# Weight hi/lo split for lanes 2 and 3 of the FFN input projections: subtraction moved from the vector engine to an accumulating DMA

A Trainium2 kernel in raw Bass, reviewed for correctness before it was run.

## The reference

~~~python
import jax, jax.numpy as jnp
from jax import lax
import numpy as np
D_MODEL = 1024
BATCH = 1
SEQ = 512
DEPTH = 2
N_MIXERS = 2
MEM_LEN = 256
EPS = 1e-6
HG_HEADS = 8
HG_DIM = D_MODEL // HG_HEADS
HG_WIDTH = HG_HEADS * HG_DIM
HG_CHUNK = 64
GM_CHUNK = 128
GM_GROUPS = 8
GM_WIDTH = 2 * D_MODEL
GM_GROUP_DIM = GM_WIDTH // GM_GROUPS
XA_HEADS = 4
XA_DIM = D_MODEL // XA_HEADS
XA_WIDTH = XA_HEADS * XA_DIM
D_FF = 2816
N_HGRN = (DEPTH + 1) // 2
N_GMLP = DEPTH // 2
HG_IN = 4 * HG_WIDTH + XA_WIDTH
GM_IN = 2 * GM_WIDTH + XA_WIDTH
kernel_name = "hybrid_hgrn2_gmlp_memory_macaron"
def rmsnorm(x, g):
    xf = x.astype(jnp.float32)
    y = xf * lax.rsqrt(jnp.mean(xf * xf, axis=-1, keepdims=True) + EPS)
    return (y * g.astype(jnp.float32)).astype(x.dtype)
def layernorm(x, g, b):
    xf = x.astype(jnp.float32)
    mu = jnp.mean(xf, axis=-1, keepdims=True)
    xc = xf - mu
    y = xc * lax.rsqrt(jnp.mean(xc * xc, axis=-1, keepdims=True) + EPS)
    return (y * g.astype(jnp.float32) + b.astype(jnp.float32)).astype(x.dtype)
def swiglu_ffn(h, w_in, w_out):
    gate, up = jnp.split(h @ w_in, 2, axis=-1)
    return (jax.nn.silu(gate) * up) @ w_out
def memory_attention(zq, mem_k, mem_v):
    B, T, _ = zq.shape
    q = zq.reshape(B, T, XA_HEADS, XA_DIM)
    s = jnp.einsum('bthd,bmhd->bhtm', q, mem_k).astype(jnp.float32) * (XA_DIM ** -0.5)
    p = jax.nn.softmax(s, axis=-1).astype(mem_v.dtype)
    o = jnp.einsum('bhtm,bmhd->bthd', p, mem_v)
    return o.reshape(B, T, XA_WIDTH)
def hgrn2_recurrence(q, k, v, log_f):
    B, T, H, Dk = q.shape
    Dv = v.shape[-1]
    n = T // HG_CHUNK
    def to_chunks(a):
        return a.reshape(B, n, HG_CHUNK, H, a.shape[-1]).transpose(1, 0, 3, 2, 4)
    qc, kc, vc, lc = to_chunks(q), to_chunks(k), to_chunks(v), to_chunks(log_f)
    causal = jnp.tril(jnp.ones((HG_CHUNK, HG_CHUNK), dtype=bool))
    def step(S, inp):
        qn, kn, vn, ln = inp
        b = jnp.cumsum(ln, axis=2)
        b_last = b[:, :, -1:, :]
        q_dec = qn * jnp.exp(b)
        k_inv = kn * jnp.exp(-b)
        a = jnp.einsum('bhtk,bhsk->bhts', q_dec, k_inv)
        a = jnp.where(causal, a, 0.0)
        o = jnp.einsum('bhts,bhsv->bhtv', a, vn) + jnp.einsum('bhtk,bhkv->bhtv', q_dec, S)
        S_new = jnp.exp(b_last[:, :, 0, :])[..., None] * S + jnp.einsum(
            'bhsk,bhsv->bhkv', kn * jnp.exp(b_last - b), vn)
        return S_new, o
    S0 = jnp.zeros((B, H, Dk, Dv), jnp.float32)
    _, o = lax.scan(step, S0, (qc, kc, vc, lc))
    return o.transpose(1, 0, 3, 2, 4).reshape(B, T, H, Dv)
def hgrn2_mixer(zq, zf, zi, zg, lb, gnorm_g):
    B, T, _ = zq.shape
    shp = (B, T, HG_HEADS, HG_DIM)
    q = jax.nn.silu(zq.astype(jnp.float32)).reshape(shp)
    lbh = lb.astype(jnp.float32).reshape(HG_HEADS, HG_DIM)
    f = lbh + (1.0 - lbh) * jax.nn.sigmoid(zf.astype(jnp.float32).reshape(shp))
    k = 1.0 - f
    v = zi.astype(jnp.float32).reshape(shp)
    o = hgrn2_recurrence(q, k, v, jnp.log(f))
    o = rmsnorm(o, gnorm_g) * jax.nn.silu(zg.astype(jnp.float32).reshape(shp))
    return o.reshape(B, T, HG_WIDTH).astype(zq.dtype)
def chunked_spatial_gating(zu, zv, ln_g, ln_b, w_s, b_s):
    B, T, _ = zu.shape
    n = T // GM_CHUNK
    u = jax.nn.gelu(zu, approximate=False)
    v = layernorm(jax.nn.gelu(zv, approximate=False), ln_g, ln_b)
    vc = v.reshape(B, n, GM_CHUNK, GM_GROUPS, GM_GROUP_DIM)
    causal = jnp.tril(jnp.ones((GM_CHUNK, GM_CHUNK), dtype=bool))
    w = jnp.where(causal[None], w_s, 0.0).astype(v.dtype)
    mixed = jnp.einsum('gts,bnsgc->bntgc', w, vc) + b_s.T.astype(v.dtype)[None, None, :, :, None]
    return u * mixed.reshape(B, T, GM_WIDTH)
def setup_inputs(seed: int = 0) -> dict:
    key = jax.random.key(seed)
    ks = iter(jax.random.split(key, 32))
    def nrm(shape, scale):
        return jax.random.normal(next(ks), shape, jnp.float32) * scale
    def gain(shape):
        return 1.0 + nrm(shape, 0.05)
    return {
        "x": nrm((BATCH, SEQ, D_MODEL), 1.0),
        "mem": nrm((BATCH, MEM_LEN, D_MODEL), 1.0),
        "mem_norm": gain((D_MODEL,)),
        "lb_logits": nrm((DEPTH + 1, HG_WIDTH), 0.1),
        "ffn1_norm": gain((DEPTH, D_MODEL)),
        "ffn1_w_in": nrm((DEPTH, D_MODEL, 2 * D_FF), D_MODEL ** -0.5),
        "ffn1_w_out": nrm((DEPTH, D_FF, D_MODEL), D_FF ** -0.5),
        "mix_norm": gain((DEPTH, D_MODEL)),
        "mem_w_kv": nrm((DEPTH, D_MODEL, 2 * XA_WIDTH), D_MODEL ** -0.5),
        "hgrn_w_in": nrm((N_HGRN, D_MODEL, HG_IN), D_MODEL ** -0.5),
        "hgrn_gnorm": gain((N_HGRN, HG_DIM)),
        "hgrn_w_out": nrm((N_HGRN, HG_WIDTH + XA_WIDTH, D_MODEL), (HG_WIDTH + XA_WIDTH) ** -0.5),
        "gmlp_w_in": nrm((N_GMLP, D_MODEL, GM_IN), D_MODEL ** -0.5),
        "gmlp_ln_g": gain((N_GMLP, GM_WIDTH)),
        "gmlp_ln_b": nrm((N_GMLP, GM_WIDTH), 0.02),
        "gmlp_w_s": nrm((N_GMLP, GM_GROUPS, GM_CHUNK, GM_CHUNK), GM_CHUNK ** -0.5),
        "gmlp_b_s": 1.0 + nrm((N_GMLP, GM_GROUPS, GM_CHUNK), 0.1),
        "gmlp_w_out": nrm((N_GMLP, GM_WIDTH + XA_WIDTH, D_MODEL), (GM_WIDTH + XA_WIDTH) ** -0.5),
        "ffn2_norm": gain((DEPTH, D_MODEL)),
        "ffn2_w_in": nrm((DEPTH, D_MODEL, 2 * D_FF), D_MODEL ** -0.5),
        "ffn2_w_out": nrm((DEPTH, D_FF, D_MODEL), D_FF ** -0.5),
        "final_norm": gain((D_MODEL,)),
    }
def reference(x, mem, mem_norm, lb_logits, ffn1_norm, ffn1_w_in, ffn1_w_out, mix_norm, mem_w_kv,
              hgrn_w_in, hgrn_gnorm, hgrn_w_out, gmlp_w_in, gmlp_ln_g, gmlp_ln_b, gmlp_w_s, gmlp_b_s,
              gmlp_w_out, ffn2_norm, ffn2_w_in, ffn2_w_out, final_norm):
    B, T, _ = x.shape
    M = mem.shape[1]
    mem_n = rmsnorm(mem, mem_norm)
    lower_bounds = jnp.cumsum(jax.nn.softmax(lb_logits.astype(jnp.float32), axis=0), axis=0)
    for i in range(DEPTH):
        x = x + 0.5 * swiglu_ffn(rmsnorm(x, ffn1_norm[i]), ffn1_w_in[i], ffn1_w_out[i])
        h = rmsnorm(x, mix_norm[i])
        mk, mv = jnp.split(mem_n @ mem_w_kv[i], 2, axis=-1)
        mk = mk.reshape(B, M, XA_HEADS, XA_DIM)
        mv = mv.reshape(B, M, XA_HEADS, XA_DIM)
        j = i // N_MIXERS
        if i % N_MIXERS == 0:
            z = h @ hgrn_w_in[j]
            zq, zf, zi, zg, zx = jnp.split(z, [HG_WIDTH, 2 * HG_WIDTH, 3 * HG_WIDTH, 4 * HG_WIDTH], axis=-1)
            o_mix = hgrn2_mixer(zq, zf, zi, zg, lower_bounds[i], hgrn_gnorm[j])
            w_out = hgrn_w_out[j]
        else:
            z = h @ gmlp_w_in[j]
            zu, zv, zx = jnp.split(z, [GM_WIDTH, 2 * GM_WIDTH], axis=-1)
            o_mix = chunked_spatial_gating(zu, zv, gmlp_ln_g[j], gmlp_ln_b[j], gmlp_w_s[j], gmlp_b_s[j])
            w_out = gmlp_w_out[j]
        o_mem = memory_attention(zx, mk, mv)
        x = x + jnp.concatenate([o_mix, o_mem], axis=-1) @ w_out
        x = x + 0.5 * swiglu_ffn(rmsnorm(x, ffn2_norm[i]), ffn2_w_in[i], ffn2_w_out[i])
    return rmsnorm(x, final_norm)
_drawn_inputs = setup_inputs
def setup_inputs(seed=0):
    import zlib
    import numpy as np
    out = dict(_drawn_inputs(seed))
    spreads = {}
    factors = {'mem_norm': 8.0,
     'lb_logits': 49.357,
     'gmlp_ln_g': 18.53,
     'gmlp_ln_b': 46.871,
     'hgrn_gnorm': 5.54,
     'gmlp_b_s': 6.622,
     'ffn2_norm': 6.035}
    for name, (base, spread) in spreads.items():
        noise = np.random.default_rng([zlib.crc32(name.encode()), seed]).standard_normal(out[name].shape)
        drawn = base * np.exp(spread * noise) if base else spread * noise
        out[name] = __import__('jax').numpy.asarray(drawn.astype(out[name].dtype))
    for name, factor in factors.items():
        out[name] = (out[name] * factor).astype(out[name].dtype)
    return out
~~~

## The kernel before

This version passed the check below.

Parts that the change does not touch are left out, as marked.

~~~python
from contextlib import ExitStack
import numpy as np
import concourse.bass as bass
from concourse import mybir
from concourse.alu_op_type import AluOpType as ALU
F32 = mybir.dt.float32
F32R = mybir.dt.float32r
I32 = mybir.dt.int32
ACT = mybir.ActivationFunctionType
AX_X = mybir.AxisListType.X
P = 128
EPS = 1e-6
D = 1024
DB = D // P
T = 512
MEM = 256
MB = MEM // P
FF = 2816
FB = FF // P
HEADS = 8
CHUNK = 64
NCH = T // CHUNK
TB = T // P
GW = 2048
GB = GW // P
GROUPS = 8
XH = 4
XSCALE = 256 ** -0.5
KU = 8
LANES = 4
VECTORS = (("mem_norm", DB), ("ffn1_norm", 2 * DB), ("mix_norm", 2 * DB), ("ffn2_norm", 2 * DB),
           ("final_norm", DB), ("lb_logits", 3 * DB), ("hgrn_gnorm", 1), ("gmlp_ln_g", GB), ("gmlp_ln_b", GB))
ROWS = {}
# ... lines 34 to 37 left out
NROWS = _at
# ... lines 39 to 50 left out
def hybrid_trunk(nc, a, out):
# ... lines 52 to 58 left out
    LAST_QUAD = Phase.quad
# ... lines 60 to 66 left out
    OUT_ROWS = {"ffn_out": [(0, 0, 8), (8, 8, 8), (16, 16, FB - 16)],
                "hgrn_out": [(8, 16, 8), (0, 0, 8)],
                "gmlp_out": [(16, 16, 8), (0, 0, 8), (8, 8, 8)]}
    GAINS = [ROWS["ffn1_norm"], ROWS["mix_norm"], ROWS["ffn2_norm"],
             ROWS["ffn1_norm"] + DB, ROWS["mix_norm"] + DB, ROWS["ffn2_norm"] + DB, ROWS["final_norm"]]
    k_scratch = nc.dram_tensor("k_scratch", (32, P, MEM), F32).ap()
    v_scratch = nc.dram_tensor("v_scratch", (32, P, MEM), F32).ap()
    with ExitStack() as ctx:
        def sb(name, shape, dt=F32):
            return ctx.enter_context(nc.sbuf_tensor(name, shape, dt))
        sems = {}
        def sem(name):
            if name not in sems:
                sems[name] = ctx.enter_context(nc.semaphore(name))
            return sems[name]
        x = sb("x", [P, DB, T])
        with nc.sbuf_tensor("raw", [P, LANES, KU, P], F32) as raw:
# ... lines 84 to 96 left out
        with nc.sbuf_tensor("h_hi", [P, DB, T], F32R) as h_hi, nc.sbuf_tensor("h_lo", [P, DB, T], F32R) as h_lo:
# ... lines 98 to 100 left out
        with nc.sbuf_tensor("act_hi", [P, 24, T], F32R) as act_hi, nc.sbuf_tensor("act_lo", [P, 24, T], F32R) as act_lo:
            pass
        work = sb("work", [P, 48, T])
        acc = [ctx.enter_context(nc.psum_tensor(f"acc{i}", [P, T], F32)) for i in range(LANES)]
        mix = [ctx.enter_context(nc.psum_tensor(f"mix{i}", [P, T], F32)) for i in range(4)]
# ... lines 106 to 248 left out
        class Hgrn:
# ... lines 250 to 376 left out
            def scalar(self, act, h, j, own, mixer, finish):
                n = h - 1
                g_at = self.ph.g0 + 2 * XH + LANES * h
                if j == 0:
# ... lines 381 to 386 left out
                    if mixer:
                        act.wait_ge(acc_read, g_at)
                        act.activation(tmp[:, 3, :], tmp[:, 2, :], ACT.Exp, scale=-1.0).then_inc(sem("g_exp"), 1)
                        act.wait_ge(sem("g_exp"), n + 1)
                        act.activation(tmp[:, 3, :], tmp[:, 3, :], ACT.Identity, bias=ones[:, 0:1]).then_inc(sem("g_den"), 1)
                    if own:
                        act.wait_ge(acc_read, g_at + 1)
                        act.activation(tmp[:, 1, :], tmp[:, 0, :], ACT.Exp, scale=-1.0).then_inc(sem("q_exp"), 1)
                        act.wait_ge(sem("q_exp"), h + 1)
                        act.activation(tmp[:, 1, :], tmp[:, 1, :], ACT.Identity, bias=ones[:, 0:1]).then_inc(sem("q_den"), 1)
                    if mixer:
                        act.wait_ge(sem("v_turned"), n + 1)
                        act.activation(self.v_t, mix[3][:], ACT.Copy).then_inc(sem("v_t_ready"), 1)
                        act.wait_ge(sem("khat_turned"), n + 1)
                        act.activation(self.khat_t, mix[0][:], ACT.Copy).then_inc(sem("khat_t_ready"), 1)
                    if finish:
                        act.wait_ge(sem("o_gated"), n)
                        act.activation(act_hi[:, h - 2, :], tmp[:, 4, :], ACT.Copy).then_inc(sem("o_hi"), 1)
                if j == 2 and own:
                    act.wait_ge(acc_read, g_at + 2)
                    act.activation(tmp[:, 3, :], tmp[:, 2, :], ACT.Exp, scale=-1.0).then_inc(sem("f_exp"), 1)
                    act.wait_ge(sem("f_exp"), h + 1)
                    act.activation(tmp[:, 3, :], tmp[:, 3, :], ACT.Identity, bias=ones[:, 0:1]).then_inc(sem("f_den"), 1)
                    act.wait_ge(sem("f_ready"), h + 1)
                    act.activation(tmp[:, 2, :], tmp[:, 3, :], ACT.Ln).then_inc(sem("logf_ready"), 1)
                if j == 3:
# ... lines 413 to 417 left out
                    if own:
                        act.wait_ge(sem("b_ready"), h + 1)
                        act.activation(self.eb, self.b, ACT.Exp).then_inc(sem("eb_ready"), 1)
                        act.activation(self.enb, self.b, ACT.Exp, scale=-1.0).then_inc(sem("enb_ready"), 1)
                        act.wait_ge(sem("rest_ready"), h + 1)
                        act.activation(tmp[:, 2, :], tmp[:, 2, :], ACT.Exp).then_inc(sem("rest_exp"), 1)
            def pool(self, pool, h, j, own, mixer, finish):
# ... lines 425 to 435 left out
                if j == 2 and own:
                    pool.wait_ge(sem("f_ready"), h + 1)
                    stand_alone(pool)
                    pool.tensor_scalar(self.k, tmp[:, 3, :], -1.0, 1.0, ALU.mult, ALU.add).then_inc(sem("k_ready"), 1)
                if j == 3 and own:
                    if mixer:
# ... lines 442 to 451 left out
        class Gmlp:
# ... lines 453 to 500 left out
            def v_vector(self, dve, it, j, first=False):
                c = LANES * it + j
                if not (first and j == 0):
                    b = (j - 1) % 2
                    dve.wait_ge(unit_done, LANES * (self.ph.q0 + 2) + c)
                    if not first or j == 3:
                        dve.wait_ge(sem("v_blk_turned"), c - 2)
                    dve.tensor_tensor(tmp[:, b, :], acc[(j - 1) % LANES][:], rstd[:], ALU.mult).then_inc(acc_read, 1)
            def v_stats(self, dve, it, j):
                if j >= 2:
# ... lines 511 to 514 left out
            def v_stats_end(self, dve):
# ... lines 516 to 519 left out
                dve.tensor_scalar(self.v_rstd.rearrange("p (n z) -> p n z", z=1), self.mean_var[:, :, 1:2], EPS, None,
                                  ALU.add).then_inc(sem("v_var"), 1)
                dve.wait_ge(sem("v_std"), 1)
                dve.reciprocal(self.v_rstd, self.v_rstd).then_inc(sem("v_rstd"), 1)
            def v_scalar(self, act, it, j, first=False):
                c = LANES * it + j
                if not (first and j < 2):
                    act.wait_ge(sem("v_blk_turned"), c - 1)
                    act.activation(work[:, c - 2, :], mix[(j - 2) % 2][:], ACT.Copy).then_inc(sem("v_stored"), 1)
                if not (first and j < 1):
                    act.wait_ge(acc_read, self.ph.g0 + 2 * XH + c)
                    b = (j - 1) % 2
                    act.activation(tmp[:, b, :], tmp[:, b, :], ACT.Gelu).then_inc(sem("v_gelu"), 1)
            def u_vector(self, dve, it, j):
# ... lines 534 to 537 left out
                else:
                    dve.wait_ge(sem("v_blk_turned"), GB)
                dve.tensor_tensor(tmp[:, j % 2, :], acc[j][:], rstd[:], ALU.mult).then_inc(acc_read, 1)
            def u_scalar(self, act, it, j):
                c = LANES * it + j
# ... lines 543 to 563 left out
            def mix_vector(self, dve, bt, j):
# ... lines 565 to 569 left out
                dve.scalar_tensor_tensor(q_row[:], self.row_sums[:, g, :], vecs[:, bass.ds(ROWS["gmlp_ln_b"] + m, 1)],
                                         bs_all[:, g, :], ALU.mult, ALU.add).then_inc(sem("q_row_ready"), 1)
                dve.wait_ge(sem("q_row_ready"), m + 1)
                dve.wait_ge(sem("mixing_done"), m + 1)
                t = tmp[:, 4 + j % 2, :]
                dve.scalar_tensor_tensor(t.rearrange("p (n t) -> p n t", n=TB),
                                         mix[j % 2][:].rearrange("p (n t) -> p n t", n=TB),
                                         vecs[:, bass.ds(ROWS["gmlp_ln_g"] + m, 1)],
                                         q_row[:].rearrange("p (o t) -> p o t", o=1).to_broadcast([P, TB, P]),
                                         ALU.mult, ALU.add).then_inc(sem("mixed_ready"), 1)
            def rest_vector(self, dve, bt, j):
                m, t = LANES * bt + j, tmp[:, 4 + j % 2, :]
# ... lines 582 to 589 left out
            def mix_scalar(self, act, bt, j):
                m = LANES * bt + j
                act.wait_ge(sem("mix_prod"), m + 1)
                act.activation(act_hi[:, m, :], tmp[:, 4 + j % 2, :], ACT.Copy).then_inc(sem("mix_hi"), 1)
        v_stats_sb = sb("v_stats_sb", [P, TB, 4, 6])
        in_phases = [i for i, (kind, _) in enumerate(phases) if kind.endswith("_in")]
# ... lines 596 to 603 left out
        def _(sp):
            for mb in range(MB):
                sp.dma_start(mem_raw[:, mb, :], a["mem"][0, mb * P:(mb + 1) * P, :]).then_inc(sem(f"mem_loaded{mb}"), 16)
            def load(q, j, src, nkb=KU, fresh=False):
                if not fresh:
                    sp.wait_ge(unit_done, LANES * q + j - 3)
                    stand_alone(sp)
                sp.dma_start(raw[:, j, 0:nkb, :], src).then_inc(w_loaded[j], 16)
            def cols(block):
                return bass.ds(block * P, P)
# ... lines 614 to 657 left out
            for tb in range(TB):
                sp.wait_ge(sem("rows_by_vector" if tb % 2 == 0 else "rows_by_scalar"), tb // 2 + 1)
                sp.dma_start(out_v[:, tb, :], out_rows[:, tb, :]).then_inc(sem("stored"), 16)
            sp.wait_ge(sem("stored"), 16 * TB)
        @block.tensor
        def _(pe):
            pe.wait_ge(sem("consts"), 4)
            for mb in range(MB):
                pe.wait_ge(sem(f"mem_loaded{mb}"), 16)
                for kb in range(DB):
                    m = pe.transpose(mix[kb // 2][:, (kb % 2) * MEM + mb * P:(kb % 2) * MEM + (mb + 1) * P],
                                     mem_raw[:, mb, kb * P:(kb + 1) * P], ident[:])
                    if mb == MB - 1 and kb % 2:
                        m.then_inc(sem("mem_turned"), 1)
            pe.wait_ge(sem("gain_loaded"), 16)
            pe.transpose(acc[2][:, 0:DB], vec_rows[0:DB, :], ident[0:DB, 0:DB]).then_inc(sem("vecs_turned"), 1)
            def turn_vectors():
                pe.wait_ge(sem("mem_rstd_wide"), MB)
                for mb in range(MB):
                    pe.matmul(acc[3][:, mb * P:(mb + 1) * P], tmp[:, 5, mb * P:(mb + 1) * P], ident[:], start=True,
                              stop=True)
                pe.wait_ge(sem("rows_loaded"), 16 * (len(VECTORS) - 1))
                pe.transpose(acc[3][:, MEM:MEM + NROWS], vec_rows[0:NROWS, :],
                             ident[0:NROWS, 0:NROWS]).then_inc(sem("vecs_turned"), 1)
            def turn_x(u):
                if u == 0:
                    pe.wait_ge(sem("x_loaded"), 16)
                if u >= 2:
                    pe.wait_ge(sem("x_ready"), u - 1)
                for tb in range(TB):
                    m = pe.transpose(mix[2 + u % 2][:, tb * P:(tb + 1) * P], x_raw[:, tb, u * P:(u + 1) * P], ident[:])
                m.then_inc(sem("x_turned"), 1)
            def unit(q, j, operands, bank, start, stop, each=None):
                pe.wait_ge(w_lo_ready, LANES * q + j + 1)
                last = len(operands) - 1
                for i, (hi, lo) in enumerate(operands):
                    if each:
                        each(i)
                    pe.matmul(bank, w_hi[:, j, i, :], hi, start=(start and i == 0), stop=False)
                    pe.matmul(bank, w_hi[:, j, i, :], lo, start=False, stop=False)
                    m = pe.matmul(bank, w_lo[:, j, i, :], hi, start=False, stop=(stop and i == last))
                m.then_inc(unit_done, 1)
            mem_parts = [(mem_hi[:, k, :], mem_lo[:, k, :]) for k in range(DB)]
            def mem_block(k):
                pe.wait_ge(sem("mem_lo_ready"), k // 2 + 1)
            def kv_turn(q, j, first=False):
                n = LANES * q + j
                pe.wait_ge(acc_read, n + 1)
                if not (first and j < 2):
                    pe.wait_ge(sem("v_staged"), n - 1)
                for mb in range(MB):
                    m = pe.transpose(mix[j % 2][:, mb * P:(mb + 1) * P], tmp[:, j, mb * P:(mb + 1) * P], ident[:])
                m.then_inc(sem("kv_turned"), 1)
            def kv_body(it, first=False):
                for j in range(LANES):
                    if first and j == 2:
                        pe.wait_ge(sem("vecs_ready"), 1)
                    if first and j == 3:
                        pe.wait_ge(sem("vecs_ready"), 2)
                    if not first:
                        pe.wait_ge(acc_read, LANES * it + j - 3)
                    unit(it, j, mem_parts, acc[j][:, 0:MEM], True, True, mem_block if first and j == 0 else None)
                    if first and j == 1:
                        turn_vectors()
                    if j:
                        kv_turn(it, j - 1, first)
                    elif not first:
                        kv_turn(it - 1, 3)
                    if type(it) is int and it < 2:
                        turn_x(LANES * it + j)
            kv_body(0, first=True)
            kv_body(1)
            loop(pe, 2, 8, kv_body)
            kv_turn(7, 3)
            h_parts = [(h_hi[:, k, :], h_lo[:, k, :]) for k in range(DB)]
            def in_unit(ph, s, it, j, first=False):
                def each(i):
                    pe.wait_ge(h_lo_ready, DB * s + i + 1)
                pe.wait_ge(acc_read, ph.g0 + LANES * it + j - 3)
                unit(ph.q0 + it, j, h_parts, acc[j][:], True, True, each if first and j == 0 else None)
                if first and j == 0:
                    if s == 0:
                        pe.wait_ge(sem("v_staged"), 32)
                    pe.wait_ge(sq_sum_ready, DB * (s + 1))
                    pe.matmul(mix[3][:], ones[:], sq_sum, start=True, stop=True).then_inc(ss_done, 1)
            s = n_ffn = 0
            for i, (kind, ph) in enumerate(phases):
                if kind == "ffn_in":
                    def body(it, first=False):
                        for j in range(LANES):
                            in_unit(ph, s, it, j, first)
                    body(0, first=True)
                    loop(pe, 1, FB // 2, body)
                elif kind == "hgrn_in":
                    att, hg = mixes[i]
                    for u in range(12):
                        in_unit(ph, s, u // LANES, u % LANES, first=(u == 0))
                        att.tensor(pe, u)
                    def body(h, finish=True):
                        for j in range(LANES):
                            in_unit(ph, s, 2 + h, j)
                            hg.tensor(pe, h, j, finish)
                    body(1, finish=False)
                    loop(pe, 2, HEADS, body)
                elif kind == "gmlp_in":
                    att, gm = mixes[i]
                    for u in range(12):
                        in_unit(ph, s, u // LANES, u % LANES, first=(u == 0))
                        gm.setup_tensor(pe, u)
                        if u >= 8:
                            gm.v_tensor(pe, 0, u - 8, first=True)
                        att.tensor(pe, u)
                    def v_body(it):
                        for j in range(LANES):
                            in_unit(ph, s, 2 + it, j)
                            gm.v_tensor(pe, it, j)
                    loop(pe, 1, 4, v_body)
                    for j in range(LANES):
# ... lines 776 to 784 left out
                else:
                    rows = OUT_ROWS[kind]
                    def body(it, beside=None):
                        for r, (_, a0, nkb) in enumerate(rows):
                            parts = [(act_hi[:, a0 + k, :], act_lo[:, a0 + k, :]) for k in range(nkb)]
                            for g in range(LANES):
                                def each(k):
                                    if kind == "ffn_out":
                                        pe.wait_ge(act_lo_ready, FB * n_ffn + a0 + k + 1)
                                    elif a0 == 16:
                                        pe.wait_ge(sem("o_mem_lo"), 2 * XH * (n_ffn // 2 + 1))
                                    elif kind == "hgrn_out":
                                        pe.wait_ge(sem("o_lo"), k + 1)
# ... lines 798 to 839 left out
        def _(dve):
            def lo(q, j, nkb=KU):
                dve.wait_ge(w_hi_ready, LANES * q + j + 1)
                dve.tensor_tensor(w_lo[:, j, 0:nkb], raw[:, j, 0:nkb], f32(w_hi[:, j, 0:nkb]), ALU.subtract).then_inc(w_lo_ready, 1)
            dve.wait_ge(sem("vecs_turned"), 1)
            dve.tensor_copy(vecs[:, 0:DB], acc[2][:, 0:DB]).then_inc(sem("vecs_ready"), 1)
            dve.wait_ge(sem("vecs_ready"), 1)
            def mem_rest(n):
# ... lines 848 to 851 left out
            for kb in range(DB):
                dve.wait_ge(sem("mem_turned"), kb // 2 + 1)
                g = ROWS["mem_norm"] + kb
                dve.tensor_scalar(mem_g[:, kb, :], mix[kb // 2][:, (kb % 2) * MEM:(kb % 2 + 1) * MEM], vecs[:, g:g + 1],
                                  None, ALU.mult).then_inc(sem("mem_gained"), 1)
                if kb == 3:
                    lo(0, 0)
# ... lines 859 to 863 left out
            dve.wait_ge(sem("mem_squared"), MB)
            dve.tensor_scalar(mss, mss, 1.0 / D, EPS, ALU.mult, ALU.add).then_inc(sem("mem_var"), 1)
            dve.wait_ge(sem("mem_std"), 1)
            dve.reciprocal(mss, mss).then_inc(sem("mem_rstd"), 1)
# ... lines 868 to 872 left out
            dve.wait_ge(sem("vecs_turned"), 2)
            dve.tensor_copy(rstd[:, 0:MEM], acc[3][:, 0:MEM]).then_inc(sem("mem_rstd_ready"), 1)
            dve.tensor_copy(vecs[:], acc[3][:, MEM:MEM + NROWS]).then_inc(sem("vecs_ready"), 1)
            dve.wait_ge(sem("mem_rstd_ready"), 1)
            def take_x(u):
                dve.wait_ge(sem("x_turned"), u + 1)
                dve.tensor_copy(x[:, u, :], mix[2 + u % 2][:]).then_inc(sem("x_ready"), 1)
            def lower_bounds():
# ... lines 881 to 888 left out
                dve.wait_ge(sem("lb_exp"), 1)
                dve.tensor_tensor(top, e[0], e[1], ALU.add).then_inc(sem("lb_step"), 1)
                dve.wait_ge(sem("lb_step"), 3)
                dve.tensor_tensor(top, top, e[2], ALU.add).then_inc(sem("lb_step"), 1)
                dve.wait_ge(sem("lb_step"), 4)
                dve.reciprocal(top, top).then_inc(sem("lb_step"), 1)
                dve.wait_ge(sem("lb_step"), 5)
                dve.tensor_tensor(small[:, 24:32], e[0], top, ALU.mult).then_inc(sem("lb_step"), 1)
                dve.wait_ge(sem("lb_step"), 6)
                dve.tensor_scalar(small[:, 32:40], small[:, 24:32], -1.0, 1.0, ALU.mult, ALU.add).then_inc(sem("lb_step"), 1)
                dve.wait_ge(sem("lb_step"), 7)
            def gained(s, m_, t):
                g = GAINS[s] + m_
                dve.tensor_scalar(t, x[:, m_, :], vecs[:, bass.ds(g, 1)], None, ALU.mult).then_inc(xg_ready, 1)
            def h_rest(s, m_, t):
                dve.wait_ge(h_hi_ready, DB * s + m_ + 1)
                dve.tensor_tensor(h_lo[:, m_, :], t, f32(h_hi[:, m_, :]), ALU.subtract).then_inc(h_lo_ready, 1)
            def kv_body(it, first=False):
                def take(j):
                    dve.wait_ge(unit_done, LANES * it + j + 1)
                    if not first:
                        dve.wait_ge(sem(f"k_stored{j}"), 16 * it)
                        dve.wait_ge(sem("kv_turned"), LANES * it + j - 3)
                    dve.tensor_tensor(tmp[:, j, 0:MEM], acc[j][:, 0:MEM], rstd[:, 0:MEM], ALU.mult).then_inc(acc_read, 1)
                    if type(it) is int and it < 2:
                        take_x(LANES * it + j)
# ... lines 915 to 931 left out
            def norm_stats(s):
                dve.wait_ge(ss_done, s + 1)
                dve.tensor_scalar(rstd[:], mix[3][:], 1.0 / D, EPS, ALU.mult, ALU.add).then_inc(var_ready, 1)
                dve.wait_ge(std_ready, s + 1)
                dve.reciprocal(rstd[:], rstd[:]).then_inc(rstd_ready, 1)
                dve.wait_ge(rstd_ready, s + 1)
            s = n_ffn = 0
            for i, (kind, ph) in enumerate(phases):
                if kind == "ffn_in":
                    if i == 0:
                        for j in range(LANES):
                            dve.wait_ge(sem(f"k_stored{j}"), 16 * 8)
                            dve.wait_ge(sem(f"kv_stored{j}"), 16 * 8)
                    def body(it, first=False):
                        f0 = FB * n_ffn + 2 * it
                        def gate(j):
                            dve.wait_ge(unit_done, LANES * (ph.q0 + it) + j + 1)
                            dve.tensor_tensor(tmp[:, j, :], acc[j][:], rstd[:], ALU.mult).then_inc(acc_read, 1)
                        def up(j):
                            gate(j)
                            dve.wait_ge(acc_read, ph.g0 + LANES * it + j + 1)
                            dve.wait_ge(silu_done, f0 + j // 2 + 1)
                            dve.tensor_tensor(tmp[:, j, :], tmp[:, j, :], tmp[:, j - 1, :], ALU.mult).then_inc(prod_done, 1)
                        def rest(j):
                            f = 2 * it + j // 2
                            dve.wait_ge(act_hi_ready, f0 + j // 2 + 1)
                            dve.tensor_tensor(act_lo[:, f, :], tmp[:, j, :], f32(act_hi[:, f, :]),
                                              ALU.subtract).then_inc(act_lo_ready, 1)
                        lo(ph.q0 + it, 2)
                        if first:
                            norm_stats(s)
                        gate(0)
                        lo(ph.q0 + it, 3)
                        up(1)
                        lo(ph.q0 + it + 1, 0)
                        rest(1)
                        gate(2)
                        lo(ph.q0 + it + 1, 1)
                        up(3)
                        rest(3)
                    body(0, first=True)
                    loop(dve, 1, FB // 2, body)
                elif kind == "hgrn_in":
                    att, hg = mixes[i]
                    for u in range(12):
                        if u == 1:
                            norm_stats(s)
                        att.vector(dve, u)
                        if u >= 8:
                            hg.vector(dve, 0, u - 8, True, False, False)
                        lo(*ahead(ph.q0 + u // LANES, u % LANES))
                    def body(h, finish=True):
                        for j in range(LANES):
                            hg.vector(dve, h, j, True, True, finish)
                            lo(*ahead(ph.q0 + 2 + h, j))
                    body(1, finish=False)
                    loop(dve, 2, HEADS, body)
                elif kind == "gmlp_in":
                    att, gm = mixes[i]
                    for u in range(12):
# ... lines 992 to 1029 left out
                else:
# ... lines 1031 to 1034 left out
                    final = s == len(in_phases)
                    def body(it, beside=None, last=False):
                        def take(g):
                            m_, t = LANES * it + g, tmp[:, 4 + g % 2, :]
                            dve.wait_ge(unit_done, LANES * (ph.q0 + nr * it + nr - 1) + g + 1)
                            dve.scalar_tensor_tensor(x[:, m_, :], acc[g][:], scale, x[:, m_, :], ALU.mult,
                                                     ALU.add).then_inc(acc_read, 1)
                            dve.wait_ge(acc_read, ph.g0 + m_ + 1)
                            if final and m_ >= 2:
# ... lines 1044 to 1087 left out
            dve.wait_ge(ss_done, s + 1)
            dve.tensor_scalar(fin, acc[0][:, 0:TB], 1.0 / D, EPS, ALU.mult, ALU.add).then_inc(var_ready, 1)
            dve.wait_ge(std_ready, s + 1)
            dve.reciprocal(fin, fin).then_inc(rstd_ready, 1)
# ... lines 1092 to 1097 left out
        def _(act):
            act.dma_start(vec_rows[0:DB, :], a["mem_norm"].rearrange("(r c) -> r c", c=P)).then_inc(sem("gain_loaded"), 16)
            act.preload_act_table(ACT.Sqrt)
            def hi(q, j, nkb=KU):
                act.wait_ge(w_loaded[j], 16 * (q + 1))
                act.activation(w_hi[:, j, 0:nkb], raw[:, j, 0:nkb], ACT.Copy).then_inc(w_hi_ready, 1)
            hi(0, 0)
            for n in range(DB // 2):
                pr = slice(2 * n, 2 * n + 2)
                act.wait_ge(sem("mem_gained"), 2 * n + 2)
                act.activation(mem_hi[:, pr, :], mem_g[:, pr, :], ACT.Copy).then_inc(sem("mem_hi_ready"), 1)
            hi(0, 1)
            for mb in range(MB):
# ... lines 1111 to 1116 left out
            def h_top(s, m_, t):
                act.wait_ge(xg_ready, DB * s + m_ + 1)
                act.activation(h_hi[:, m_, :], t, ACT.Copy).then_inc(h_hi_ready, 1)
            def kv_body(it, first=False):
                def take(q, j, first):
                    act.wait_ge(sem("kv_turned"), LANES * q + j + 1)
                    if not first:
                        act.wait_ge(sem(f"kv_stored{j}"), 16 * q)
                    act.activation(tmp[:, j, MEM:2 * MEM], mix[j % 2][:, 0:MEM], ACT.Copy).then_inc(sem("v_staged"), 1)
                for j in range(LANES):
                    if first and j == 1:
# ... lines 1128 to 1132 left out
                    if j >= 2:
                        take(it, j - 2, first)
                    if not (first and j == 1):
                        hi(*ahead(it, j))
                take(it, 2, first)
            kv_body(0, first=True)
            kv_body(1)
            act.wait_ge(sem("lb_shifted"), 3)
            act.activation(small[:, 72:96], small[:, 72:96], ACT.Exp).then_inc(sem("lb_exp"), 1)
            loop(act, 2, 8, kv_body)
            act.wait_ge(sem("kv_turned"), 32)
            act.wait_ge(sem("kv_stored3"), 16 * 7)
            act.activation(tmp[:, 3, MEM:2 * MEM], mix[1][:, 0:MEM], ACT.Copy).then_inc(sem("v_staged"), 1)
            def root(s):
                act.wait_ge(var_ready, s + 1)
                act.activation(rstd[:], rstd[:], ACT.Sqrt).then_inc(std_ready, 1)
            s = n_ffn = 0
            for i, (kind, ph) in enumerate(phases):
                if kind == "ffn_in":
                    def body(it, first=False):
                        f0 = FB * n_ffn + 2 * it
                        def silu(j):
                            act.wait_ge(acc_read, ph.g0 + LANES * it + j + 1)
                            act.activation(tmp[:, j, :], tmp[:, j, :], ACT.Silu).then_inc(silu_done, 1)
                        def top(j):
                            act.wait_ge(prod_done, f0 + j // 2 + 1)
                            act.activation(act_hi[:, 2 * it + j // 2, :], tmp[:, j, :], ACT.Copy).then_inc(act_hi_ready, 1)
                        hi(ph.q0 + it, 2)
                        if first:
                            root(s)
                        silu(0)
                        hi(ph.q0 + it, 3)
                        top(1)
                        hi(ph.q0 + it + 1, 0)
                        silu(2)
                        hi(ph.q0 + it + 1, 1)
                        top(3)
                    body(0, first=True)
                    loop(act, 1, FB // 2, body)
                elif kind == "hgrn_in":
                    att, hg = mixes[i]
                    for u in range(12):
                        if u == 1:
                            root(s)
                            act.preload_act_table_set("natural_log_exp_and_others")
                        att.scalar(act, u)
                        if u >= 8:
                            hg.scalar(act, 0, u - 8, True, False, False)
                        hi(*ahead(ph.q0 + u // LANES, u % LANES))
                    def body(h, finish=True):
                        for j in range(LANES):
                            hg.scalar(act, h, j, True, True, finish)
                            hi(*ahead(ph.q0 + 2 + h, j))
                    body(1, finish=False)
                    loop(act, 2, HEADS, body)
                elif kind == "gmlp_in":
                    att, gm = mixes[i]
                    for u in range(12):
                        if u == 1:
                            root(s)
                        att.scalar(act, u)
# ... lines 1194 to 1201 left out
                    for j in range(LANES):
                        if j == 0:
                            gm.v_scalar(act, 4, 0)
                        else:
                            if j == 1:
                                act.wait_ge(sem("v_blk_turned"), GB)
                                act.activation(work[:, GB - 1, :], mix[1][:], ACT.Copy).then_inc(sem("v_stored"), 1)
                            gm.u_scalar(act, 0, j - 1)
                        hi(*ahead(ph.q0 + 6, j))
# ... lines 1211 to 1226 left out
                else:
                    nr = len(OUT_ROWS[kind])
                    s += 1
                    final = s == len(in_phases)
                    def body(it, beside=None, last=False):
                        def take(g):
                            m_, t = LANES * it + g, tmp[:, 4 + g % 2, :]
                            if not final:
                                h_top(s, m_, t)
                            else:
                                act.wait_ge(sem("out_turned"), m_ + 1)
                                act.activation(out_rows[:, :, m_ * P:(m_ + 1) * P],
                                               mix[g][:].rearrange("p (tb c) -> p tb c", tb=TB),
                                               ACT.Copy).then_inc(sem("out_staged"), 1)
                        for r in range(nr):
                            for g in range(LANES):
# ... lines 1243 to 1282 left out
            for tb in (1, 3):
                act.activation(out_rows[:, tb, :], out_rows[:, tb, :], ACT.Copy,
                               scale=fin[:, tb:tb + 1]).then_inc(sem("rows_by_scalar"), 1)
        @block.gpsimd
        def _(pool):
# ... lines 1288 to 1312 left out
            def squares(s, m_, source, count):
                pool.wait_ge(source, count)
                if not (type(m_) is int and m_ == 0 and s == 0):
                    pool.wait_ge(sq_sum_ready, DB * s + m_)
                pool.tensor_tensor(sq_one, x[:, m_, :], x[:, m_, :], ALU.mult).then_inc(sq_ready, 1)
                pool.wait_ge(sq_ready, DB * s + m_ + 1)
                pool.tensor_tensor(sq_sum, sq_sum, sq_one, ALU.add).then_inc(sq_sum_ready, 1)
            def store_k(q, j):
                pool.wait_ge(acc_read, LANES * q + j + 1)
                stand_alone(pool)
                pool.dma_start(k_scratch[LANES * q + j], tmp[:, j, 0:MEM]).then_inc(sem(f"k_stored{j}"), 16)
            def store_v(q, j):
                pool.wait_ge(sem("v_staged"), LANES * q + j + 1)
                stand_alone(pool)
                pool.dma_start(v_scratch[LANES * q + j], tmp[:, j, MEM:2 * MEM]).then_inc(sem(f"kv_stored{j}"), 16)
            def kv_body(it, first=False):
                for j in range(LANES):
                    if j == 3:
                        squares(0, it, sem("x_ready"), it + 1)
                    if j == 0:
                        if not first:
                            store_v(it - 1, 3)
                    store_k(it, j)
                    if j:
                        store_v(it, j - 1)
            kv_body(0, first=True)
            loop(pool, 1, 8, kv_body)
            store_v(7, 3)
            s = 0
            for i, (kind, ph) in enumerate(phases):
                if kind == "hgrn_in":
                    att, hg = mixes[i]
                    att.load(pool)
                    pool.memset(hg.a_m, 0.0).then_inc(sem("masks"), 1)
                    for j in range(LANES):
                        hg.pool(pool, 0, j, True, False, False)
                    def body(h, finish=True):
                        for j in range(LANES):
                            hg.pool(pool, h, j, True, True, finish)
                    body(1, finish=False)
                    loop(pool, 2, HEADS, body)
                    for j in range(LANES):
                        hg.pool(pool, HEADS, j, False, True, True)
                    hg.pool(pool, HEADS + 1, 0, False, False, True)
                elif kind == "gmlp_in":
                    att, gm = mixes[i]
                    att.load(pool)
                    def body(bt):
                        for j in range(LANES):
                            gm.mix_pool(pool, bt, j)
                    loop(pool, 0, 4, body)
                elif not kind.endswith("_in"):
                    if kind == "hgrn_out":
                        mixes[in_phases[4]][1].setup_pool(pool)
                    s += 1
                    pool.wait_ge(ss_done, s)
                    pool.wait_ge(sem("sq_zeroed"), s - 1) if s > 1 else None
                    if kind == "gmlp_out":
                        pool.wait_ge(sem("mix_lo"), GB)
# ... lines 1372 to 1378 left out
_INS = ["x", "mem", "mem_norm", "lb_logits", "ffn1_norm", "ffn1_w_in", "ffn1_w_out", "mix_norm", "mem_w_kv",
        "hgrn_w_in", "hgrn_gnorm", "hgrn_w_out", "gmlp_w_in", "gmlp_ln_g", "gmlp_ln_b", "gmlp_w_s", "gmlp_b_s",
        "gmlp_w_out", "ffn2_norm", "ffn2_w_in", "ffn2_w_out", "final_norm"]
_OUTS = [((1, T, D), "float32")]
def kernel(**inputs):
# ... lines 1384 to 1387 left out
    for name in _INS:
        arr = np.ascontiguousarray(inputs[name])
        arrays[f"in_{name}_dram"] = arr
        args[name] = nc.dram_tensor(f"in_{name}_dram", arr.shape, mybir.dt.from_np(arr.dtype),
                                    kind="ExternalInput").ap()
    outs = []
    for i, (shape, dtype) in enumerate(_OUTS):
        dt = mybir.dt.from_np(np.dtype(dtype))
        outs.append(nc.dram_tensor(f"out_{i}_dram", shape, dt, kind="ExternalOutput").ap())
# ... lines 1397 to 1400 left out
~~~

## The change

The vector engine forms the low part of every streamed weight block as `raw - w_hi`. For lanes 2 and 3 of each `ffn_in` trip the change takes that work off it. The scalar engine writes the rounded block negated into `w_hi`, an accumulating DMA on the GpSimd queue adds it onto `raw` in place, and the scalar engine then flips `w_hi` back to positive. The tensor engine waits on a per-lane `w_flipped` semaphore, and the vector engine advances `w_lo_ready` by two so that the running count used by all other units stays valid.

~~~diff
--- before.py
+++ after.py
@@ -686,10 +686,12 @@
                     pe.wait_ge(sem("x_ready"), u - 1)
                 for tb in range(TB):
                     m = pe.transpose(mix[2 + u % 2][:, tb * P:(tb + 1) * P], x_raw[:, tb, u * P:(u + 1) * P], ident[:])
                 m.then_inc(sem("x_turned"), 1)
-            def unit(q, j, operands, bank, start, stop, each=None):
+            def unit(q, j, operands, bank, start, stop, each=None, flipped=None):
                 pe.wait_ge(w_lo_ready, LANES * q + j + 1)
+                if flipped is not None:
+                    pe.wait_ge(sem(f"w_flipped{j}"), flipped)
                 last = len(operands) - 1
                 for i, (hi, lo) in enumerate(operands):
                     if each:
                         each(i)
@@ -729,13 +731,13 @@
             kv_body(1)
             loop(pe, 2, 8, kv_body)
             kv_turn(7, 3)
             h_parts = [(h_hi[:, k, :], h_lo[:, k, :]) for k in range(DB)]
-            def in_unit(ph, s, it, j, first=False):
+            def in_unit(ph, s, it, j, first=False, flipped=None):
                 def each(i):
                     pe.wait_ge(h_lo_ready, DB * s + i + 1)
                 pe.wait_ge(acc_read, ph.g0 + LANES * it + j - 3)
-                unit(ph.q0 + it, j, h_parts, acc[j][:], True, True, each if first and j == 0 else None)
+                unit(ph.q0 + it, j, h_parts, acc[j][:], True, True, each if first and j == 0 else None, flipped)
                 if first and j == 0:
                     if s == 0:
                         pe.wait_ge(sem("v_staged"), 32)
                     pe.wait_ge(sq_sum_ready, DB * (s + 1))
@@ -744,9 +746,9 @@
             for i, (kind, ph) in enumerate(phases):
                 if kind == "ffn_in":
                     def body(it, first=False):
                         for j in range(LANES):
-                            in_unit(ph, s, it, j, first)
+                            in_unit(ph, s, it, j, first, (FB // 2) * n_ffn + it + 1 if j >= 2 else None)
                     body(0, first=True)
                     loop(pe, 1, FB // 2, body)
                 elif kind == "hgrn_in":
                     att, hg = mixes[i]
@@ -956,13 +958,12 @@
                             f = 2 * it + j // 2
                             dve.wait_ge(act_hi_ready, f0 + j // 2 + 1)
                             dve.tensor_tensor(act_lo[:, f, :], tmp[:, j, :], f32(act_hi[:, f, :]),
                                               ALU.subtract).then_inc(act_lo_ready, 1)
-                        lo(ph.q0 + it, 2)
+                        dve.sem_inc(w_lo_ready, 2)
                         if first:
                             norm_stats(s)
                         gate(0)
-                        lo(ph.q0 + it, 3)
                         up(1)
                         lo(ph.q0 + it + 1, 0)
                         rest(1)
                         gate(2)
@@ -1156,14 +1157,22 @@
                             act.activation(tmp[:, j, :], tmp[:, j, :], ACT.Silu).then_inc(silu_done, 1)
                         def top(j):
                             act.wait_ge(prod_done, f0 + j // 2 + 1)
                             act.activation(act_hi[:, 2 * it + j // 2, :], tmp[:, j, :], ACT.Copy).then_inc(act_hi_ready, 1)
-                        hi(ph.q0 + it, 2)
+                        def minus_hi(j):
+                            act.wait_ge(w_loaded[j], 16 * (ph.q0 + it + 1))
+                            act.activation(w_hi[:, j], raw[:, j], ACT.Copy, scale=-1.0).then_inc(w_hi_ready, 1)
+                        def flip(j):
+                            act.wait_ge(sem(f"w_rest_summed{j}"), 16 * ((FB // 2) * n_ffn + it + 1))
+                            act.activation(w_hi[:, j], f32(w_hi[:, j]), ACT.Copy, scale=-1.0).then_inc(sem(f"w_flipped{j}"), 1)
+                        minus_hi(2)
                         if first:
                             root(s)
                         silu(0)
-                        hi(ph.q0 + it, 3)
+                        minus_hi(3)
+                        flip(2)
                         top(1)
+                        flip(3)
                         hi(ph.q0 + it + 1, 0)
                         silu(2)
                         hi(ph.q0 + it + 1, 1)
                         top(3)
@@ -1339,9 +1348,16 @@
             loop(pool, 1, 8, kv_body)
             store_v(7, 3)
             s = 0
             for i, (kind, ph) in enumerate(phases):
-                if kind == "hgrn_in":
+                if kind == "ffn_in":
+                    def body(it):
+                        for j in (2, 3):
+                            pool.wait_ge(w_hi_ready, LANES * (ph.q0 + it) + j + 1)
+                            stand_alone(pool)
+                            pool.dma_start(raw[:, j], f32(w_hi[:, j]), accum_op=ALU.add).then_inc(sem(f"w_rest_summed{j}"), 16)
+                    loop(pool, 0, FB // 2, body)
+                elif kind == "hgrn_in":
                     att, hg = mixes[i]
                     att.load(pool)
                     pool.memset(hg.a_m, 0.0).then_inc(sem("masks"), 1)
                     for j in range(LANES):
~~~

## The check

The check is the build for the chip, then a run in the instruction-level simulator with its race detector on. The run must end, and the outputs must be finite and agree with the reference within bounds. The ways it can end:

A. it passes
B. a data race: two accesses to the same memory (SBUF, PSUM or DRAM) that nothing orders, a PSUM bank conflict among them
C. a semaphore race: a wait that different increments can meet, or an increment or clear that is not ordered with a wait and can change what the wait sees
D. deadlock or hang: instructions wait on each other for ever, whether the build finds the cycle, the simulator stops, or the run times out
E. NaN or inf turns up in an output or on the way
F. wrong values: finite, but they differ from the reference by more than the check allows
G. a read of memory that was never written or still holds another tile's data, or an access out of bounds
H. the build refuses the kernel: no space, an operand or instruction that the hardware rules do not allow, or a check of the builder such as low-precision accumulation
I. the chip stops the program with an error

## The review, before the run

**Where the low part lands.** The PE still reads `w_lo[:, j, i, :]`, but the DMA writes `raw[:, j]`, so the change is right only if the two share bytes. The declaration is left out. The SP load supports sharing: it waits `unit_done >= LANES*q + j - 3`, which is the end of PE unit (q-1, j). A separate staging buffer would need only the end of `lo`. SP already writes `raw` as F32 by DMA, so another F32 DMA write there is nothing new to the builder.

**Ordering on raw and w_hi, lane j in {2, 3}, trip q.**
- Load to negated copy: `minus_hi` waits `w_loaded[j] >= 16*(q+1)`.
- Copy to DMA: Pool waits `w_hi_ready >= 4q+j+1`. ACT increments run (q,2), (q,3), (q+1,0), (q+1,1) as before, because `flip` uses another semaphore.
- DMA to flip: ACT waits `w_rest_summed{j}` for its full multiple of 16. That covers the read of `w_hi` and the write of `raw`.
- Flip to PE: `w_flipped{j}` covers both operands transitively.
- PE to next load: the existing `unit_done` wait.

No gap found.

**Counts.** There are 4 `ffn_in` phases of 11 trips. Each trip gives one flip and one 16-count DMA per lane. PE waits `11*n_ffn + it + 1` and ACT waits 16 times that, ending at 44 and 704. `n_ffn` already drives `f0` and `act_lo_ready`, so it must advance once per FFN. Two DMAs never share a semaphore in flight: the next needs the following `minus_hi(j)`, which ACT issues after `flip(j)` has waited.

**w_lo_ready.** Each trip adds 2 by `sem_inc` and 2 by `lo(q+1, 0)` and `lo(q+1, 1)`, which is 4 as before. An early count of 4q+3 or 4q+4 is harmless, since lanes 2 and 3 also wait for `w_flipped`.

The weak point is the order of `sem_inc` against the preceding `lo(q, 1)`. If it overtook that increment, the count would go from 4q+1 to 4q+3, and the wait for unit (q,1) at 4q+2 could pass too soon. The Trainium skill's PSUM page warns that a sequencer-only increment does not wait for earlier engine work to complete.

In the loop, `up(3)` comes between: it waits for its own `acc_read`, issued after `lo(q+1, 1)` on a FIFO engine, then for `silu_done`. `rest(3)` then waits `act_hi_ready`. That closes the steady state.

At phase 0, waits on `k_stored` and `kv_stored` come before the body. At later phases the tail of the output phase does, and it is mostly not shown. Whether every entry has a completion wait after the last `lo` is not provable here. On timing, unit (q,0) alone is 24 matmuls of 512 columns, against one 1024-element subtract. This place deserves the least trust.

**Deadlock.** ACT runs `minus_hi(2)`, `silu(0)`, `minus_hi(3)`, `flip(2)`, `top(1)`, `flip(3)`, `hi(q+1, 0)`, `silu(2)`.
- `silu(0)` and `top(1)` need only units 0 and 1, which do not depend on flips.
- `flip(2)` and `flip(3)` need Pool DMAs that depend on already issued copies.
- `silu(2)` needs unit 2, after `flip(2)`.
- DVE does `up(1)` before `lo(q+1, 0)`, so `top(1)` is fed.
- In the first trip `norm_stats` waits for `ss_done`, which follows unit 0.
- Pool had no FFN-input work. Its earlier squares precede the loop, and its later squares wait for the output phase anyway.

No cycle.

**Phase edges.** `hi(ph.q0 + it + 1, 0/1)` leaves only lanes 0 and 1 prepared ahead, so `minus_hi` covers exactly lanes 2 and 3. Other callers keep `flipped=None`.

**Numerics.** Negation commutes with rounding to nearest. `raw + (-hi)` is an exact small residual. The second rounding in `flip` changes nothing. Only the last rounding of the low part is lost, which is negligible.

**Legality.** Accumulating DMA is issued from GpSimd, as the skill's DMA page requires, with F32 on both sides and no cast. Shapes match at [P, KU, P]. `ACT.Copy` with a scale is already used. Four extra semaphores are few.

Chances: A 0.64, B 0.06, C 0.14, D 0.03, E 0.01, F 0.04, G 0.02, H 0.05, I 0.01.

Forecast: A.

## The result

The version read memory that it had not written, or went out of bounds.

~~~text
RuntimeError: Attempt to read data for sbuf tensor w_lo (id: 8) accessed memory that's potentially conflicting with
  - raw (line 83, 
~~~

## The repair

A later version passed the same check. Against the failing version:

~~~diff
--- before.py
+++ after.py
@@ -681,22 +681,22 @@
                              ident[0:NROWS, 0:NROWS]).then_inc(sem("vecs_turned"), 1)
             def turn_x(u):
                 if u == 0:
                     pe.wait_ge(sem("x_loaded"), 16)
                 if u >= 2:
                     pe.wait_ge(sem("x_ready"), u - 1)
                 for tb in range(TB):
                     m = pe.transpose(mix[2 + u % 2][:, tb * P:(tb + 1) * P], x_raw[:, tb, u * P:(u + 1) * P], ident[:])
                 m.then_inc(sem("x_turned"), 1)
-            def unit(q, j, operands, bank, start, stop, each=None, flipped=None):
+            def unit(q, j, operands, bank, start, stop, each=None, summed=None):
                 pe.wait_ge(w_lo_ready, LANES * q + j + 1)
-                if flipped is not None:
-                    pe.wait_ge(sem(f"w_flipped{j}"), flipped)
+                if summed is not None:
+                    pe.wait_ge(sem(f"w_rest_summed{j}"), 16 * summed)
                 last = len(operands) - 1
                 for i, (hi, lo) in enumerate(operands):
                     if each:
                         each(i)
                     pe.matmul(bank, w_hi[:, j, i, :], hi, start=(start and i == 0), stop=False)
                     pe.matmul(bank, w_hi[:, j, i, :], lo, start=False, stop=False)
                     m = pe.matmul(bank, w_lo[:, j, i, :], hi, start=False, stop=(stop and i == last))
                 m.then_inc(unit_done, 1)
             mem_parts = [(mem_hi[:, k, :], mem_lo[:, k, :]) for k in range(DB)]
@@ -726,23 +726,23 @@
                     elif not first:
                         kv_turn(it - 1, 3)
                     if type(it) is int and it < 2:
                         turn_x(LANES * it + j)
             kv_body(0, first=True)
             kv_body(1)
             loop(pe, 2, 8, kv_body)
             kv_turn(7, 3)
             h_parts = [(h_hi[:, k, :], h_lo[:, k, :]) for k in range(DB)]
-            def in_unit(ph, s, it, j, first=False, flipped=None):
+            def in_unit(ph, s, it, j, first=False, summed=None):
                 def each(i):
                     pe.wait_ge(h_lo_ready, DB * s + i + 1)
                 pe.wait_ge(acc_read, ph.g0 + LANES * it + j - 3)
-                unit(ph.q0 + it, j, h_parts, acc[j][:], True, True, each if first and j == 0 else None, flipped)
+                unit(ph.q0 + it, j, h_parts, acc[j][:], True, True, each if first and j == 0 else None, summed)
                 if first and j == 0:
                     if s == 0:
                         pe.wait_ge(sem("v_staged"), 32)
                     pe.wait_ge(sq_sum_ready, DB * (s + 1))
                     pe.matmul(mix[3][:], ones[:], sq_sum, start=True, stop=True).then_inc(ss_done, 1)
             s = n_ffn = 0
             for i, (kind, ph) in enumerate(phases):
                 if kind == "ffn_in":
                     def body(it, first=False):
@@ -1152,32 +1152,29 @@
                 if kind == "ffn_in":
                     def body(it, first=False):
                         f0 = FB * n_ffn + 2 * it
                         def silu(j):
                             act.wait_ge(acc_read, ph.g0 + LANES * it + j + 1)
                             act.activation(tmp[:, j, :], tmp[:, j, :], ACT.Silu).then_inc(silu_done, 1)
                         def top(j):
                             act.wait_ge(prod_done, f0 + j // 2 + 1)
                             act.activation(act_hi[:, 2 * it + j // 2, :], tmp[:, j, :], ACT.Copy).then_inc(act_hi_ready, 1)
-                        def minus_hi(j):
-                            act.wait_ge(w_loaded[j], 16 * (ph.q0 + it + 1))
-                            act.activation(w_hi[:, j], raw[:, j], ACT.Copy, scale=-1.0).then_inc(w_hi_ready, 1)
-                        def flip(j):
-                            act.wait_ge(sem(f"w_rest_summed{j}"), 16 * ((FB // 2) * n_ffn + it + 1))
-                            act.activation(w_hi[:, j], f32(w_hi[:, j]), ACT.Copy, scale=-1.0).then_inc(sem(f"w_flipped{j}"), 1)
-                        minus_hi(2)
+                        def less_hi(j):
+                            act.wait_ge(w_hi_ready, LANES * (ph.q0 + it) + j + 1)
+                            act.activation(w_lo[:, j], f32(w_hi[:, j]), ACT.Copy, scale=-1.0).then_inc(sem("w_less_hi"), 1)
+                        hi(ph.q0 + it, 2)
+                        less_hi(2)
                         if first:
                             root(s)
                         silu(0)
-                        minus_hi(3)
-                        flip(2)
+                        hi(ph.q0 + it, 3)
+                        less_hi(3)
                         top(1)
-                        flip(3)
                         hi(ph.q0 + it + 1, 0)
                         silu(2)
                         hi(ph.q0 + it + 1, 1)
                         top(3)
                     body(0, first=True)
                     loop(act, 1, FB // 2, body)
                 elif kind == "hgrn_in":
                     att, hg = mixes[i]
                     for u in range(12):
@@ -1341,27 +1338,30 @@
                     if j == 0:
                         if not first:
                             store_v(it - 1, 3)
                     store_k(it, j)
                     if j:
                         store_v(it, j - 1)
             kv_body(0, first=True)
             loop(pool, 1, 8, kv_body)
             store_v(7, 3)
-            s = 0
+            s = n_ffn = 0
             for i, (kind, ph) in enumerate(phases):
                 if kind == "ffn_in":
+                    w = ffn_w[n_ffn][0]
                     def body(it):
                         for j in (2, 3):
-                            pool.wait_ge(w_hi_ready, LANES * (ph.q0 + it) + j + 1)
+                            pool.wait_ge(sem("w_less_hi"), FB * n_ffn + 2 * it + j - 1)
                             stand_alone(pool)
-                            pool.dma_start(raw[:, j], f32(w_hi[:, j]), accum_op=ALU.add).then_inc(sem(f"w_rest_summed{j}"), 16)
+                            pool.dma_start(w_lo[:, j], w[:, :, bass.ds(((j % 2) * FB + 2 * it + j // 2) * P, P)],
+                                           accum_op=ALU.add).then_inc(sem(f"w_rest_summed{j}"), 16)
                     loop(pool, 0, FB // 2, body)
+                    n_ffn += 1
                 elif kind == "hgrn_in":
                     att, hg = mixes[i]
                     att.load(pool)
                     pool.memset(hg.a_m, 0.0).then_inc(sem("masks"), 1)
                     for j in range(LANES):
                         hg.pool(pool, 0, j, True, False, False)
                     def body(h, finish=True):
                         for j in range(LANES):
                             hg.pool(pool, h, j, True, True, finish)
~~~

## Which parts matter

Each of these was run through the same check:

- only the part of the repair at lines 690 to 693 (from `def unit(q, j, operands, bank, start, stop, each=None, flipped=None):`) of the failing version: read memory that it had not written, or went out of bounds, as before
- only the part of the repair at lines 1350 to 1359 (from `s = 0`) of the failing version: deadlocked ("DeadlockException: Deadlock detected! / simulate(): machine quiescent with 52 timeline(s) still parked — deadlock: /   core 0 I-10203: parked on SemWait { wait: SyncWait { sync_type: semaphore, id: 227, ant_name: Some("w_rest_summed2"), wait_mode: sem_ge_imm, wait_value: Some(16), wait_reg: None }, receive_overhead_ns: 8 }")
- the repair without its part at lines 690 to 693 (from `def unit(q, j, operands, bank, start, stop, each=None, flipped=None):`) of the failing version: deadlocked ("DeadlockException: Deadlock detected! / simulate(): machine quiescent with 46 timeline(s) still parked — deadlock: /   core 0 I-10211: parked on SemWait { wait: SyncWait { sync_type: semaphore, id: 107, ant_name: Some("acc_read"), wait_mode: sem_ge_imm, wait_value: Some(35), wait_reg: None }, receive_overhead_ns: 8 }")
- the repair without its part at lines 1350 to 1359 (from `s = 0`) of the failing version: read memory that it had not written, or went out of bounds ("RuntimeError: Attempt to read data for sbuf tensor raw (id: 7) accessed memory that's potentially conflicting with /   - w_lo (line 76, ")

## Why

**The fault.** `raw` and `w_lo` are two tensors over overlapping SBUF bytes. `raw` is allocated in its own scope, `with nc.sbuf_tensor("raw", [P, LANES, KU, P], F32) as raw:`. The declaration of `w_lo` is left out, but the tool message names both tensors for one access. The simulator remembers under which tensor bytes were last written and refuses a read through the other one.

Before the change, every unit's low part was written under the name it was read by: `lo` wrote `w_lo[:, j, 0:nkb]` and the tensor engine read `w_lo[:, j, i, :]`. The change removes `lo` for lanes 2 and 3 of the `ffn_in` trips. The new low part is written by `pool.dma_start(raw[:, j], f32(w_hi[:, j]), accum_op=ALU.add)`, under `raw`. `unit` was not changed to match and still issues `pe.matmul(bank, w_lo[:, j, i, :], hi, ...)`.

**Order of events,** first trip of the first `ffn_in` phase, lane 2:
1. SP loads the block into `raw[:, 2]`.
2. ACT writes the negated rounding to `w_hi[:, 2]`.
3. Pool's DMA adds it into `raw[:, 2]`.
4. ACT flips `w_hi[:, 2]` and increments `w_flipped2`.
5. PE passes both waits in `unit` and reads `w_lo[:, 2, 0, :]`.

No write through `w_lo` lies between steps 1 and 5, so the bytes belong to `raw`. This gives "Attempt to read data for sbuf tensor w_lo (id: 8) accessed memory that's potentially conflicting with" `raw (line 83`. The message names no instruction; that lane 2 of this trip is the first is read from the code.

Waiting on the DMA itself does not help. With only the `unit` part of the repair, PE waits `w_rest_summed{j}` for the full 16 per trip, and the read is refused as before.

**What removes it.** Two parts act together. `less_hi` copies the negated high part into `w_lo[:, j]`, so the bytes pass to `w_lo` by a plain write. Pool's DMA then accumulates into `w_lo[:, j]`. Its addend now comes from the weights in DRAM, because `less_hi` has overwritten the raw block. PE then reads bytes last written as `w_lo`.

The part runs agree:
- Without the Pool part, the DMA still targets `raw`, while `less_hi`, which nothing orders against it there, writes `w_lo`. An accumulate reads its destination, and the refusal, with the names exchanged, fits that read coming after the write: `raw (id: 7)` against `w_lo (line 76, `.
- With the Pool part alone, Pool's first wait is for `w_less_hi` at 1, which nothing increments. ACT reaches `flip(2)` and parks on `w_rest_summed2` at 16.
- Without the `unit` part, PE's unit 2 waits for `w_flipped2`, which the repair no longer increments. DVE's `gate(2)` then waits for that unit, and ACT's `silu(2)` for the third `acc_read` of the phase. This matches the printed 35 if `g0` is 32, after 32 kv units.

So the `unit` wait is a needed adjustment to the new handshake, not the cure. The renaming in `in_unit` is passed by position and changes nothing. Keeping `w_hi` positive, which drops `flip`, follows from putting the negation in `w_lo`.

**Smaller repairs.** Changing only the DMA's destination to `w_lo` should be refused as well, since the accumulate would read `raw`'s bytes as `w_lo` (not run). Letting PE read lanes 2 and 3 through a view of `raw` might pass (not run); whether the matmul accepts that view is not shown.

**Not settled.** The failing version stopped before any output was compared, so its numbers are untested. The exact byte layout of the two tensors is not printed. The repair therefore satisfies the check by a different data path; the runs do not show that the refused bytes held wrong values.

## On a chip

Probably only the checker objects: by the code, the bytes PE reads hold the intended low part, and the waits on `w_rest_summed{j}` and `w_flipped{j}` order the read after the data has landed, which the Trainium skill's page "DMA: Bandwidth & Descriptors" says the full 16 increments mean. This assumes that `w_lo` lies exactly over `raw`, lane by lane, and that PE takes these unrounded words as it takes those written by `lo`; neither is shown, and no chip run is.

## The review in hindsight

The review put its finger on the fault in its first paragraph: "The PE still reads `w_lo[:, j, i, :]`, but the DMA writes `raw[:, j]`, so the change is right only if the two share bytes." It then inferred sharing from the SP wait, correctly, and treated sharing as enough. That was the unchecked step: in this simulator, these two named tensors over the same bytes need a write under the name that the matmul later reads.

The sentence "another F32 DMA write there is nothing new to the builder" looked at the write alone. What was new was the read of `w_lo` with no write of `w_lo` before it in the trip.

The diff showed this. The two deleted `lo` calls were the only shown writes of `w_lo` for lanes 2 and 3 in those trips, and nothing replaced them. Either answer to the sharing question was bad: separate bytes would leave an old low part, and shared bytes belong to `raw`. G deserved far more than 0.02.

Much of the weight went to `dve.sem_inc(w_lo_ready, 2)`. The repair does not touch that line and passes. The ordering and counts the review derived do not conflict with any run.

## What to carry to other kernels

When two tensors are laid over the same SBUF bytes, list for each read the last write and the tensor name it used; this simulator can refuse a read through one name of bytes last written through the other, however well semaphores order them. Check this whenever a change moves a producer to another engine or to a DMA and the consumer's operand stays the same. An accumulating DMA counts as a reader of its destination, so hand the bytes over with a plain write under the new name first, make the DMA wait for that write, and remember that a write of another value, as `less_hi` makes here, destroys what the bytes held, so an addend that lay there has to come from elsewhere.
